# A change to a kernel

A Trainium2 kernel in raw Bass. Each change is traced through the code before it is run; then its result is given, and at the end why.

## The inputs

From the reference program:

~~~python
D_MODEL = 1024
BATCH = 1
SEQ = 1024
DEPTH = 2
DEC_BATCH = 8
DEC_SEQ = 8
PAST_LEN = 1024
PAGE_SIZE = 128
HEAD_DIM = 64
NSA_HEADS = 8
NSA_KV_HEADS = 2
NSA_GROUP = NSA_HEADS // NSA_KV_HEADS
NSA_WIDTH = NSA_HEADS * HEAD_DIM
KV_WIDTH = NSA_KV_HEADS * HEAD_DIM
NSA_COLS = NSA_WIDTH + 6 * KV_WIDTH + 3 * NSA_HEADS
RWKV_HEADS = 8
RWKV_WIDTH = RWKV_HEADS * HEAD_DIM
MIX_WIDTH = NSA_WIDTH + RWKV_WIDTH
DECAY_LORA = 64
ICLR_LORA = 64
GATE_LORA = 128
RW_COLS = 3 * RWKV_WIDTH + DECAY_LORA + ICLR_LORA + GATE_LORA
RW_SPLITS = (RWKV_WIDTH, RWKV_WIDTH + DECAY_LORA, 2 * RWKV_WIDTH + DECAY_LORA,
             3 * RWKV_WIDTH + DECAY_LORA, 3 * RWKV_WIDTH + DECAY_LORA + ICLR_LORA)
IN_COLS = NSA_COLS + RW_COLS
CMP_BLOCK = 32
CMP_STRIDE = 16
CMP_HIDDEN = 256
SEL_BLOCK = 64
SEL_TOPK = 8
N_LOCAL_BLOCKS = 2
WINDOW = 256
QUERY_BLOCK = 128
D_FF = 2752
CONV_WIDTH = 3
ROPE_THETA = 10000.0
NORM_EPS = 1e-6
GN_EPS = 64e-5
NEG_BIG = -1e30
~~~

The reference program's inputs, by name, type and shape:

~~~text
x_prompt: float32 [1, 1024, 1024]
x_sample: float32 [8, 8, 1024]
cache_kv: float32 [2, 80, 128, 4, 2, 64]
page_table: int32 [8, 8]
state_win: float32 [2, 8, 256, 2, 2, 64]
state_wkv: float32 [2, 8, 8, 64, 64]
state_shift: float32 [2, 8, 1792]
state_conv: float32 [2, 8, 2, 2752]
norm_mix: float32 [2, 1024]
w_in: float32 [2, 1024, 3096]
cmp_pe: float32 [2, 2, 32, 64]
cmp_w1: float32 [2, 2, 2048, 256]
cmp_w2: float32 [2, 2, 256, 64]
rw_mu: float32 [2, 1792]
rw_w0: float32 [2, 512]
rw_w_b: float32 [2, 64, 512]
rw_a0: float32 [2, 512]
rw_a_b: float32 [2, 64, 512]
rw_g_b: float32 [2, 128, 512]
rw_k_k: float32 [2, 512]
rw_k_a: float32 [2, 512]
rw_r_k: float32 [2, 8, 64]
rw_gn_w: float32 [2, 512]
rw_gn_b: float32 [2, 512]
w_out: float32 [2, 1024, 1024]
norm_ffn: float32 [2, 1024]
ffn_w_gate: float32 [2, 1024, 2752]
ffn_w_up: float32 [2, 1024, 2752]
ffn_conv_w: float32 [2, 3, 2752]
ffn_conv_b: float32 [2, 2752]
ffn_w_down: float32 [2, 2752, 1024]
norm_final: float32 [1024]
~~~

## The kernel

This version passes the check below. Parts that the changes do not touch are left out, as marked.

~~~python
from contextlib import ExitStack, contextmanager
import itertools
import math
import numpy as np
import concourse.bass as bass
from concourse import mybir
F32 = mybir.dt.float32
F32R = mybir.dt.float32r
I32 = mybir.dt.int32
ALU = mybir.AluOpType
ACT = mybir.ActivationFunctionType
AX = mybir.AxisListType
P = 128
# ... lines 14 to 17 left out
NB = 8
NQ = 8
NS = NB * NQ
NT = SEQ + NS
NTP = SEQ + P
TT = NTP // P
HD = 64
# ... lines 25 to 27 left out
FR = 14
FF = 22
# ... lines 30 to 33 left out
SCALE = HD ** -0.5
# ... lines 35 to 47 left out
def constants():
# ... lines 49 to 59 left out
    same = s[:, None] // NQ == (p % 64)[None, :] // NQ
# ... lines 61 to 70 left out
    r[SEQ::NQ] = 0
# ... lines 72 to 90 left out
    q = (np.arange(64) % NQ)[:, None]
# ... lines 92 to 101 left out
    put("seqt", np.tile((a[None, None, :] // NQ == np.arange(NB)[None, :, None]), (P, 1, 1)))
    put("seqp", (p % 64)[:, None] // NQ == np.arange(NB)[None, :])
    return c
def rope_tables():
    pos = np.arange(NTP)
    pos[SEQ:] = SEQ + (pos[SEQ:] - SEQ) % NQ
    inv = (np.float32(10000.0) ** (-np.arange(32, dtype=np.float32) / 32)).astype(np.float32)
    ang = pos.astype(np.float32)[:, None] * inv[None, :]
    return np.concatenate([np.cos(ang), np.sin(ang)], 1).astype(np.float32).reshape(TT, P, 64)
# ... lines 111 to 117 left out
def clear(sp, sems):
    nums = sorted(s.num for s in sems)
    first = nums[0]
    for n, after in zip(nums, nums[1:] + [None]):
        if after != n + 1:
            sp.sem_clear(range(first, n + 1))
            first = after
# ... lines 125 to 132 left out
_NUMBER = itertools.count()
class Scope(ExitStack):
# ... lines 135 to 137 left out
    def sb(self, name, shape, dt=F32, side=None):
        return self.enter_context(self.nc.sbuf_tensor(f"{name}_{next(_NUMBER)}", shape, dt, side=side))
    def place(self, base, tiles):
        out = []
        for name, shape in tiles:
            out.append(self.nc.alloc_sbuf_tensor_at(f"{name}_{next(_NUMBER)}", shape, F32, offset=base))
            base += math.prod(shape[1:]) * 4
        return out
    def shared(self, tiles):
        size = max(math.prod(shape[1:]) * 4 for _, shape, _ in tiles)
        self.sb("shared", [P, size // 4], F32, "right")
        return [self.nc.alloc_sbuf_tensor_at(f"{name}_{next(_NUMBER)}", shape, dt, offset=self.nc.sbuf_top) for name, shape, dt in tiles]
def ds(start, size):
    return bass.ds(start, size)
def bc(ap, n):
    return ap.unsqueeze(len(ap.shape)).to_broadcast([*ap.shape, n])
def mid(ap, n):
    return ap.unsqueeze(1).to_broadcast([ap.shape[0], n, ap.shape[1]])
def f32(ap):
    return ap.bitcast(F32)
CHUNK = 2
F_ORDER = (12, 0, 4, 1, 5, 2, 6, 3, 7, 8, 9, 10, 11, 13)
NSA_GROUPS = ((512, 256), (768, 256), (1024, 280), (0, 256), (256, 256))
NSA_STEPS = len(NSA_GROUPS) * TT + 2
UNITS = [(hp, g) for g in range(3) for hp in range(4)]
FEATURE_STEPS = 4 * len(UNITS)
AHEAD = 4
def alternate(nsa, features):
    done = 0
    for i in range(1, NSA_STEPS + 1):
        next(nsa)
        while done < FEATURE_STEPS and done * (NSA_STEPS - AHEAD) < FEATURE_STEPS * i:
            next(features)
            done += 1
    assert next(nsa, "end") == "end" and next(features, "end") == "end"
def projections(nc, ps, cst, cbuf, ptab, carried, l, first, first_in, qT, ksT, kwT, vs, vw, gate, wend, kcz, vcz, A, O, X):
    nf = len(F_ORDER)
    names = ("x_in0 x_in1 x_in2 x_in3 x_in4 g_in const_in in_misc w_in0 w_in1 w_in2 w_hi w_ready x_hi x_split squared acc_done summed sums_read rooted rs_ready rs9_ready rs9_scaled products "
             "raw_copied scaled edges mixed0 mixed raw_read sent0 sent1 shift_kept tanned "
             "n_done n_copied n_turned n_kept ta_done rotated gates_made kv_kept0 kv_kept1 kv_kept2 "
             "rk_in0 rk_in1 z_done gates_ready picked sq_ready sq_done spread cum_ready prev_ready decays ak_ready guarded kr_rooted recip_ready k_ready "
             "kkn_ready kka_ready out_ready pool_out f_kept rk_kept vec1 seed")
    with Scope(nc) as sc, stage(nc, names) as (
            block, x_in0, x_in1, x_in2, x_in3, x_in4, g_in, const_in, in_misc, w_in0, w_in1, w_in2, w_hi, w_ready, x_hi, x_split, squared, acc_done, summed, sums_read, rooted, rs_ready, rs9_ready, rs9_scaled, products,
            raw_copied, scaled, edges, mixed0, mixed, raw_read, sent0, sent1, shift_kept, tanned,
            n_done, n_copied, n_turned, n_kept, ta_done, rotated, gates_made, kv_kept0, kv_kept1, kv_kept2,
            rk_in0, rk_in1, z_done, gates_ready, picked, sq_ready, sq_done, spread, cum_ready, prev_ready, decays, ak_ready, guarded, kr_rooted, recip_ready, k_ready,
            kkn_ready, kka_ready, out_ready, pool_out, f_kept, rk_kept, vec1, seed):
        x_in, w_in, sent, kv_kept, rk_in = (x_in0, x_in1, x_in2, x_in3, x_in4), (w_in0, w_in1, w_in2), (sent0, sent1), (kv_kept0, kv_kept1, kv_kept2), (rk_in0, rk_in1)
        xh, xl, rs = carried
        sc.sb("pr_carried", [P, CARRIED])
        w_raw = sc.sb("pr_raw", [P, 3, KD * P])
        wh = sc.sb("pr_wh", [P, 2, KD * 280], F32R)
        wl = sc.sb("pr_wl", [P, 2, KD * 280], F32R)
        work = sc.sb("pr_work", [P, 4 * NT])
# ... lines 193 to 212 stand in the diff
        f_k2 = sc.sb("pr_k2", [P, U])
        kr = sc.sb("pr_kr", [P, U])
        pick = f_k2[:, 0:38]
        wide23 = sc.sb("pr_wide", [P, 2 * P])
        wide = (kcz[:, :], vcz[:, :], wide23[:, 0:P], wide23[:, P:2 * P])
        f_in = sc.sb("pr_in", [P, 2, 2, U])
        f_out = sc.sb("pr_out", [P, 6, 4, CH])
        sqk = f_out[:, :, :, :].rearrange("p c a t -> p (c a t)")[:, 0:NT]
        xr = (xm[:, 0, :], xm[:, 1, :], wa[:, :], sqk, f_in[:, :, :, :].rearrange("p u i t -> p (u i t)")[:, 0:NT])
        K_TILES = [F_ORDER.index(hp + 4) for hp in range(4)]
        SPANS = (0, 384, NT - 384)
        pieces = [(i, 0, KD) for i in range(nf)] + [(nf + n, k, 2) for n in range(len(NSA_GROUPS)) for k in range(0, KD, 2)]
        chunk0 = [KD // CHUNK * i for i in range(nf)] + [KD // CHUNK * nf + n for n in range(len(pieces) - nf + 1)]
        def raw_piece(j):
            i, k, kt = pieces[j]
            if i < nf:
                return w_raw[:, j % 3, :].rearrange("p (k m) -> p k m", k=KD)
            w = NSA_GROUPS[i - nf][1]
            return w_raw[:, j % 3, 0:2 * w].rearrange("p (k m) -> p k m", k=2)
        def weights(tile, i):
            w = P if i < nf else NSA_GROUPS[i - nf][1]
            return tile[:, i % 2, 0:KD * w].rearrange("p (k m) -> p k m", k=KD)
        sum_banks = (6, 7, 0) if l == 0 else (6, 7, 5)
        def tokens(t):
            return min(P, NT - t * P)
        def load_piece(sp, j):
            i, k, kt = pieces[j]
            if i < nf:
                w = A["w_rw"][l, F_ORDER[i]]
            else:
                c, width = NSA_GROUPS[i - nf]
                w = A["w_nsa"][l, k:k + 2, :, c:c + width].rearrange("k p m -> p k m")
            sp.dma_start(raw_piece(j), w).then_inc(w_in[j % 3], 16)
        def load_unit(sp, n):
            hp, grp = UNITS[n]
            o, w = GROUPS[grp]
            for i, f in enumerate((hp, hp + 4)):
                sp.dma_start(f_in[:, n % 2, i, 0:w], X["xmT"][f, :, o:o + w]).then_inc(rk_in[n % 2], 16)
        def store_unit(sp, n):
            hp, grp = UNITS[n]
            o, w = GROUPS[grp]
            c = o // CH
            sp.wait_ge(pool_out, 2 * n + 2)
            sp.dma_start(X["rk"][hp, :, o:o + w], f_rk[:, 0:w]).then_inc(rk_kept, 16)
            sp.wait_ge(out_ready, n + 1)
            sp.dma_start(X["arbk"][c:c + w // CH, :, hp].rearrange("c p n -> p c n"), f_out[:, 0:w // CH].rearrange("p c a t -> p c (a t)")).then_inc(f_kept, 16)
        def more_pieces(sp, j):
# ... lines 260 to 262 left out
        def nsa_sync(sp):
            for s in range(NSA_STEPS):
# ... lines 265 to 268 left out
                if 0 <= d < len(NSA_GROUPS) * TT:
# ... lines 270 to 272 left out
                    if n < 3:
                        sp.wait_ge(rotated, 2 * d + 2)
                        dst = O["kvrows"][l, rows, 256 * n:256 * n + 256] if n < 2 else X["winr"][rows, :]
                        if n == 0:
                            sp.dma_start(dst, kvt[0:m, d % 3, :]).then_inc(kv_kept[d % 3], 32)
                        else:
                            v = (vs, vw)[n - 1]
                            sp.dma_start(dst[:, 0:P], kvt[0:m, d % 3, 0:P]).then_inc(kv_kept[d % 3], 16)
# ... lines 281 to 299 left out
        def _(sp):
# ... lines 301 to 317 left out
            sp.dma_start(shi[:, :, :], A["shift_in"][l].rearrange("f p b -> p f b")).then_inc(in_misc, 16)
# ... lines 319 to 322 left out
            sp.dma_start(cs[:, :, :], A["rope"].rearrange("t p c -> p t c")).then_inc(in_misc, 16)
# ... lines 324 to 346 left out
            earbk, evT = first
# ... lines 348 to 356 left out
        def _(pool):
            def split_piece(j):
# ... lines 359 to 368 left out
                for c in range(kt // CHUNK):
# ... lines 370 to 372 left out
                    pool.tensor_tensor(lo[:, k, :], src[:, kr, :], f32(hi[:, k, :]), ALU.subtract).then_inc(w_ready, 1)
# ... lines 374 to 398 left out
        def nsa_tensor(pe):
            def turn(d):
# ... lines 401 to 405 left out
                pe.wait_ge(rotated, 2 * d + 2)
                if d >= TT + 2:
                    pe.wait_ge(n_kept, d - TT - 1)
                for i in range(1 if n < 3 else 2):
                    mm = pe.transpose(ps[:, b + i * P:b + i * P + m], kvt[0:m, d % 3, i * P:(i + 1) * P], cst["ident"][0:m, 0:m])
                mm.then_inc(n_turned, 1)
            for s in range(NSA_STEPS):
                if s < len(NSA_GROUPS) * TT:
# ... lines 414 to 418 left out
                    for k in range(KD):
                        if t == 0 and k % 2 == 0:
                            pe.wait_ge(w_ready, chunk0[nf] + 4 * n + k // 2 + 1)
                        for j, (x, y) in enumerate(((xh, wh), (xh, wl), (xl, wh))):
                            mm = pe.matmul(ps[0:m, b:b + w], x[:, k, t * P:t * P + m], weights(y, i)[:, k, :], start=(k == 0 and j == 0), stop=(k == KD - 1 and j == 2))
                    mm.then_inc(n_done, 1)
# ... lines 425 to 427 left out
        def features_tensor(pe):
            for n, (hp, grp) in enumerate(UNITS):
# ... lines 430 to 435 left out
                for half in range(2):
                    m = pe.matmul(ps[:, (5 + half) * BANK:(5 + half) * BANK + w], lora[64 * half:64 * half + 64, hp * P:(hp + 1) * P],
                                  wa[64 * half:64 * half + 64, o:o + w], start=True, stop=True)
# ... lines 439 to 499 left out
        def nsa_scalar(act):
# ... lines 501 to 513 left out
            for s in range(NSA_STEPS):
                if s < len(NSA_GROUPS) * TT:
# ... lines 516 to 521 left out
                    if s >= 3:
                        act.wait_ge(rotated, 2 * (s - 3) + 2)
                    if s >= TT + 3:
                        act.wait_ge(n_turned, s - TT - 2)
                    if n == 0 or n >= 3:
                        act.activation(kvt[0:m, s % 3, :], ps[0:m, b:b + 256], ACT.Copy, scale=scale).then_inc(n_copied, 1)
                    else:
# ... lines 529 to 532 left out
                        act.activation(kvt[0:m, s % 3, 0:P], ps[0:m, b:b + P], ACT.Copy, scale=scale).then_inc(n_copied, 1)
# ... lines 534 to 559 left out
                act.activation(f_w[:, 0:w], f_cum[:, 0:w], ACT.Exp, scale=-E05).then_inc(decays, 1)
                act.activation(f_wi[:, 0:w], f_cum[:, 0:w], ACT.Exp, scale=E05).then_inc(decays, 1)
                act.wait_ge(prev_ready, n + 1)
                act.activation(f_pw[:, 0:w], f_sw[:, 0:w], ACT.Exp, scale=-E05).then_inc(decays, 1)
                yield
                yield
        @block.scalar
        def _(act):
            def roots():
                act.wait_ge(sums_read, 1)
                act.activation(rs9[:, :], rs9[:, :], ACT.Sqrt)
                act.activation(rs[:, :], rs[:, :], ACT.Sqrt).then_inc(rooted, 1)
            if l == 0:
                act.wait_ge(g_in, 16)
                for k in range(KD):
                    act.wait_ge(x_in[k % 5], 16 * (k // 5 + 1))
                    act.activation(xh[:, k, :], xr[k % 5], ACT.Copy, scale=g[:, k:k + 1]).then_inc(x_hi, 1)
                    if k >= 2:
                        act.wait_ge(acc_done, k - 1)
                    act.activation(sq[:, k % 2, :], xr[k % 5], ACT.Square).then_inc(squared, 1)
                act.wait_ge(acc_done, KD - 1)
            else:
                roots()
            for i in range(nf):
                u, b = i % 2, 3 * (i % 2) * BANK
                act.wait_ge(products, i + 1)
                if i >= 2:
                    act.wait_ge(raw_read, i - 1)
                act.copy(raw[:, u, 1:385], ps[:, b:b + 384])
                act.copy(raw[:, u, 385:769], ps[:, b + BANK:b + BANK + 384])
                act.copy(raw[:, u, 769:1025], ps[:, b + 2 * BANK:b + 2 * BANK + 256])
                act.copy(rsm[:, u, :, 1:NQ + 1],
                         ps[:, b + 2 * BANK + 256:b + 2 * BANK + 320].rearrange("p (b q) -> p b q", b=NB)).then_inc(raw_copied, 1)
                if i == 0 and l == 0:
                    roots()
                if i - 1 in K_TILES:
                    q = K_TILES.index(i - 1)
                    act.wait_ge(in_misc, 96)
                    act.wait_ge(mixed, i)
                    if q:
                        act.wait_ge(sq_done, q)
                    act.activation(sqk, xm[:, (i - 1) % 2, :], ACT.Square, scale=vec[:, 2, q:q + 1]).then_inc(sq_ready, 1)
                if i == nf - 3:
                    act.wait_ge(guarded, 1)
                    act.activation(kr[0:96, :], kr[0:96, :], ACT.Sqrt).then_inc(kr_rooted, 1)
                if i == 3:
                    act.wait_ge(mixed, 1)
# ... lines 607 to 630 stand in the diff
                hp, grp = UNITS[n]
                o, w = GROUPS[grp]
                c = w // CH
                def parts(x):
                    return x[:, 0:w].rearrange("p (c t) -> p c t", t=CH)
                if grp < 2:
                    dve.tensor_copy(wend[:, hp, 6 * grp:6 * grp + 6], f_w[:, CH - 1:w:CH])
                else:
                    dve.tensor_copy(wend[:, hp, 12:NCH], f_w[:, CH - 1:256:CH])
                    dve.tensor_copy(wend[:, hp, NCH:NCH + NB], f_w[:, 256 + NQ - 1:w:NQ])
                dve.wait_ge(kka_ready, n + 1)
                for e in range(2):
                    hf = slice(64 * e, 64 * e + 64)
                    m = dve.tensor_tensor(f_out[hf, 0:c, 2 + e, :], parts(f_kk[n % 2])[hf], parts(f_wi)[hf], ALU.mult)
                m.then_inc(out_ready, 1)
            for n, (hp, grp) in enumerate(UNITS):
                o, w = GROUPS[grp]
                c = w // CH
                a, kk = f_a[n % 2][:, 0:w], f_kk[n % 2][:, 0:w]
                k_in = f_in[:, n % 2, 1, 0:w]
                zero = restart[:, 0:w] if grp < 2 else restart[:, 128:128 + w]
                def parts(x):
                    return x[:, 0:w].rearrange("p (c t) -> p c t", t=CH)
                if n:
                    removals(n - 1)
                yield
                dve.wait_ge(gates_ready, 2 * n + 1)
                dve.tensor_tensor_scan(f_cum[:, 0:w], zero, f_sw[:, 0:w], 0.0, ALU.mult, ALU.add).then_inc(cum_ready, 1)
                dve.wait_ge(cum_ready, n + 1)
                dve.tensor_tensor(f_sw[:, 0:w], f_cum[:, 0:w], f_sw[:, 0:w], ALU.subtract).then_inc(prev_ready, 1)
                yield
                dve.wait_ge(gates_ready, 2 * n + 2)
                if n:
                    dve.wait_ge(pool_out, 2 * n - 1)
                dve.tensor_scalar(f_k2[:, 0:w], a, vec[:, 3, hp:hp + 1], vk[:, hp:hp + 1], ALU.mult, ALU.add).then_inc(ak_ready, 1)
                dve.wait_ge(ak_ready, n + 1)
                dve.wait_ge(rk_in[n % 2], 32 * (n // 2 + 1))
                dve.tensor_tensor(f_k2[:, 0:w], f_k2[:, 0:w], k_in, ALU.mult).then_inc(k_ready, 1)
                yield
                dve.wait_ge(k_ready, n + 1)
                dve.wait_ge(spread, n + 1)
                dve.scalar_tensor_tensor(out=kk, in0=k_in, scalar=vec[:, 2, hp:hp + 1], in1=ps[:, 7 * BANK:7 * BANK + w], op0=ALU.mult, op1=ALU.mult).then_inc(kkn_ready, 1)
                dve.wait_ge(decays, 3 * n + 3)
                if n:
                    dve.wait_ge(f_kept, 16 * n)
                for e in range(2):
# ... lines 677 to 685 left out
        def _(dve):
            dve.memset(rs9[:, :], 1.0).then_inc(rs9_scaled, 1)
            dve.memset(pick[:, :], 0.0).then_inc(picked, 1)
            if l == 0:
                dve.wait_ge(g_in, 16)
                for k in range(KD):
                    dve.wait_ge(x_hi, k + 1)
                    dve.scalar_tensor_tensor(out=xl[:, k, :], in0=xr[k % 5], scalar=g[:, k:k + 1], in1=f32(xh[:, k, :]), op0=ALU.mult, op1=ALU.subtract).then_inc(x_split, 1)
# ... lines 694 to 718 left out
            for i, f in enumerate(F_ORDER):
# ... lines 720 to 726 left out
                rq = rsm[:, u, :, 1:NQ + 1]
                dve.tensor_tensor(raw[:, u, 1:SEQ + 1], raw[:, u, 1:SEQ + 1], rs[:, 0:SEQ], ALU.mult)
                dve.tensor_copy(rsm[:, u, :, 0], shi[:, f, :])
# ... lines 730 to 732 left out
                dve.tensor_copy(sho[:, f, 1:NB + 1], rsm[:, u, :, NQ]).then_inc(edges, 1)
                xs = to[:, SEQ:NT].rearrange("p (b q) -> p b q", b=NB)
                dve.tensor_tensor(to[:, 0:SEQ], raw[:, u, 0:SEQ], raw[:, u, 1:SEQ + 1], ALU.subtract)
                dve.tensor_tensor(xs, rsm[:, u, :, 0:NQ], rq, ALU.subtract).then_inc(mixed0, 1)
# ... lines 737 to 748 left out
                if 3 <= i < 7:
                    for at in (0, 32, 64):
                        hp = i - 3
                        m = dve.tensor_copy(wide[hp][at:at + 8, :].rearrange("p (h c) -> p h c", c=HD), bc(cst["ident"][at:at + 8, at + 2 * hp:at + 2 * hp + 2], HD))
# ... lines 753 to 759 left out
def turns(scan, sample, chunk):
    done = 0
    for i in range(1, SCAN_STEPS + 1):
        if i <= LEAD:
            next(chunk)
        next(scan)
        while done * (SCAN_STEPS - LEAD) < SAMPLE_STEPS * (i - LEAD):
            next(sample)
            done += 1
    assert next(scan, "end") == "end" and next(sample, "end") == "end" and next(chunk, "end") == "end"
def scan_with_samples(nc, ps, cst, l, first, first_in, early, early_in, rows_early_in, scan_kept, wend, kcz, vcz, qT, gate, ptab, A, O, X):
# ... lines 771 to 774 left out
    scan_names = ("rows_in0 rows_in1 masks_in zeroed gram turned masked at_ready ct_ready0 ct_ready1 x1_made0 x1_made1 x1_added0 x1_added1 rows_copied "
# ... lines 776 to 785 left out
    with Scope(nc) as sc, stage(nc, f"{scan_names} {sample_names} {chunk_names}") as (block, *sems):
# ... lines 787 to 790 left out
        (rows_in0, rows_in1, masks_in, zeroed, gram, turned, masked, at_ready, ct0, ct1, x1m0, x1m1, x1a0, x1a1, rows_copied,
# ... lines 792 to 801 left out
        base = nc.sbuf_base
# ... lines 803 to 808 left out
        earbk, evT = first
# ... lines 810 to 816 left out
        w2 = sc.sb("cp_w2", [P, 2, 2, HD])
# ... lines 818 to 823 left out
        XX = sc.sb("rc_XX", [P, 2, 2, 4, CH])
# ... lines 825 to 834 left out
        kn2 = sc.sb("sa_kn", [NQ, 2, 256])
        wn2 = sc.sb("sa_wn", [NQ, 2, 256])
        qs = sc.sb("sa_q", [P, NB, R4 * NQ])
# ... lines 838 to 840 left out
        vc = sc.sb("sa_vc", [64, 2, HD])
# ... lines 842 to 855 left out
        o2 = sc.sb("sa_o", [64, 2, HD])
# ... lines 857 to 870 left out
        def load_rows(sp, b):
# ... lines 872 to 880 left out
            sp.dma_start(kn2[:, u, :], kvrows[l, SEQ + b * NQ:SEQ + (b + 1) * NQ, 256:512]).then_inc(row_in[u], 16)
            sp.dma_start(wn2[:, u, :], winr[SEQ + b * NQ:SEQ + (b + 1) * NQ, :]).then_inc(row_in[u], 16)
# ... lines 883 to 1022 left out
        def chunk_vector(dve):
# ... lines 1024 to 1046 left out
            for n in range(1, LEVELS):
                yield
                x0, x1 = (eXX[:, j].rearrange("p h t -> p (h t)") for j in range(2))
                dve.wait_ge(e_z_done, n)
                dve.wait_ge(e_x_done, n)
                if n < LEVELS - 1:
                    dve.tensor_tensor(x1, x1, ps[:, BD + 256:BD + BANK], ALU.add).then_inc(e_x_added, 1)
                    dve.wait_ge(e_x_added, n)
                    dve.transpose(x0, x1).then_inc(e_x_done, 1)
                else:
                    dve.tensor_tensor(x1, x1, ps[:, BD + 256:BD + BANK], ALU.add).then_inc(e_x_done, 1)
# ... lines 1058 to 1098 left out
        def scan_tensor(pe):
            pe.wait_ge(zeroed, 1)
            for p in range(PAIRS):
                u = p % 2
                for s in range(2):
                    ab, tb, vb = 2 * s * BANK, (2 - 2 * s) * BANK, (3 - 2 * s) * BANK
# ... lines 1105 to 1124 left out
                    for h in range(4):
                        pe.transpose(ps[:, tb + h * P:tb + (h + 1) * P], arbk[:, u, s, h, 2:4, :].rearrange("p a t -> p (a t)"), cst["ident"])
# ... lines 1127 to 1130 left out
                    m.then_inc(turned, 1)
# ... lines 1132 to 1196 left out
        def scan_scalar(act):
            for p in range(PAIRS):
                for s in range(2):
                    tb, vb = (2 - 2 * s) * BANK, (3 - 2 * s) * BANK
                    act.wait_ge(turned, 2 * p + s + 1)
# ... lines 1202 to 1207 left out
                    act.copy(bkr[:, s, :, :], ps[:, tb:tb + BANK].rearrange("p (h t) -> p h t", h=4)).then_inc(rows_copied, 1)
# ... lines 1209 to 1263 left out
        def scan_vector(dve):
            for p in range(PAIRS):
# ... lines 1266 to 1281 left out
                for n in range(1, 6):
                    yield
                    for s in range(2):
                        o = (2 * s + 1) * BANK
                        x0, x1 = (XX[:, s, j].rearrange("p h t -> p (h t)") for j in range(2))
                        dve.wait_ge(z_done[s], 5 * p + n)
                        dve.wait_ge(x_done[s], 6 * p + n)
                        if n < 5:
                            dve.tensor_tensor(x1, x1, ps[:, o + 256:o + BANK], ALU.add).then_inc(x1_added[s], 1)
                            dve.wait_ge(x1_added[s], 4 * p + n)
                            dve.transpose(x0, x1).then_inc(x_done[s], 1)
                        else:
                            dve.tensor_tensor(x1, x1, ps[:, o + 256:o + BANK], ALU.add).then_inc(x_done[s], 1)
                    yield
                for s in range(2):
# ... lines 1297 to 1307 left out
                    dve.tensor_tensor(S[:, 1 - s], S[:, 1 - s], wend[:, :, 2 * p + s:2 * p + s + 1].to_broadcast([P, 4, 64]), ALU.mult).then_inc(s_ready, 1)
# ... lines 1309 to 1338 left out
        def sample_tensor(pe):
# ... lines 1340 to 1342 left out
            for c in range(NB + 1):
# ... lines 1344 to 1360 left out
                for kv in range(2):
                    for half in range(2):
                        b = (4 + 2 * kv + half) * BANK
                        for part in range(2):
                            if half == 0 and part == 0:
                                pe.wait_ge(k_even, 2 * c + kv + 1)
                                pe.wait_ge(k_odd, 2 * c + kv + 1)
                            for q in range(8 * part, 8 * part + 8):
                                m = pe.matmul(ps[:, b:b + 126], w1[:, kv, q, half * P:(half + 1) * P],
# ... lines 1370 to 1372 left out
                            if c == 0 and kv == 0 and half == 0 and part == 0:
# ... lines 1374 to 1377 left out
                            if (half, part) != (0, 1):
# ... lines 1379 to 1393 left out
                for g in range(2):
                    for half in range(2):
                        pe.matmul(ps[64 * g:64 * g + 64, BD:BD + 64], w2[:, 0, half, :], hid[:, 0, half, g, :], start=(half == 0), stop=(half == 1))
                for g in range(2):
                    vo = ps[0:64, BD + 64 + g * 64:BD + 128 + g * 64] if c < NB else ps[64 * g:64 * g + 64, BD + 64:BD + 128]
                    for half in range(2):
                        m = pe.matmul(vo, hid[:, 1, half, g, :], w2[:, 1, half, :], start=(half == 0), stop=(half == 1))
# ... lines 1401 to 1437 left out
                for n in range(2):
                    for g in range(2):
                        pe.matmul(oo[g], pwT[:, n, 32 * g:32 * g + 32], wk[:, n, P + g * HD:P + (g + 1) * HD], start=(n == 0), stop=False)
                for g in range(2):
                    m = pe.matmul(oo[g], pwT[0:8, 2, 32 * g:32 * g + 32], wn[:, P + g * HD:P + (g + 1) * HD], start=False, stop=True)
# ... lines 1443 to 1453 left out
                for n in range(8):
                    e, pp = n // 4, n % 4
                    for g in range(2):
                        pe.matmul(oo[g], pT[:, n, 32 * g:32 * g + 32], kvp[:, pp, e * 512 + 384 + g * HD:e * 512 + 384 + (g + 1) * HD], start=(n == 0), stop=False)
                for g in range(2):
                    m = pe.matmul(oo[g], pT[0:8, 8, 32 * g:32 * g + 32], kn[:, P + g * HD:P + (g + 1) * HD], start=False, stop=True)
# ... lines 1460 to 1524 left out
        def weigh(dve, first, last):
            for n in range(first, last):
# ... lines 1527 to 1533 left out
        def sample_vector(dve):
            step = Chain(dve, chain_sem)
# ... lines 1536 to 1545 left out
            step(dve.tensor_tensor(gv, gv, mid(K["hsel"], 3 * NB), ALU.mult))
            step(dve.tensor_reduce(gsel[:, :, :].rearrange("p b c -> p (b c)"), gv, AX.X, ALU.add))
            yield
            for c in range(NB + 1):
# ... lines 1550 to 1578 left out
                step(dve.tensor_reduce(st[:, 0:1], ps[0:64, BD + 256:BD + 319], AX.X, ALU.max))
# ... lines 1580 to 1587 left out
                step(dve.reciprocal(st[:, 3:4], st[:, 2:3]))
# ... lines 1589 to 1592 left out
                step(dve.tensor_reduce(im[:, :], pg[:, 1:69].rearrange("p (s c) -> p s c", c=4), AX.X, ALU.add))
# ... lines 1594 to 1598 left out
                step(dve.tensor_tensor(im2[:, 0, :], im2[:, 0, :], K["sadd"], ALU.add))
                step(dve.max(top[:, :], im2[:, 0, :]))
                yield
                step(dve.match_replace(left[:, 0, :], top[:, :], im2[:, 0, :], -3e38))
                step(dve.tensor_scalar(sel[:, :, :], left[:, :, :], -2e38, NEG, ALU.is_gt, ALU.mult))
# ... lines 1604 to 1610 left out
                step(dve.tensor_tensor_reduce(out=s_[:, 1024:1032], in0=s_[:, 1024:1032], in1=sel[:, 0, 16:17].to_broadcast([64, 8]), scale=-SCALE,
# ... lines 1612 to 1618 left out
                step(dve.reciprocal(st[:, 14:15], st[:, 13:14]))
                dve.tensor_tensor(st[:, 14:15], st[:, 14:15], gsel[:, c, 1:2], ALU.mult)
                step(dve.tensor_tensor(st[:, 7:8], st[:, 7:8], gsel[:, c, 2:3], ALU.mult))
# ... lines 1622 to 1627 left out
                step(dve.tensor_scalar(o, ps[0:64, BD + 448:BD + 512], gsel[:, c, 0:1], None, ALU.mult))
                step(dve.scalar_tensor_tensor(out=o, in0=ps[0:64, BC + 256:BC + 320], scalar=st[:, 7:8], in1=o, op0=ALU.mult, op1=ALU.add))
# ... lines 1630 to 1657 left out
        def _(sp):
# ... lines 1659 to 1689 left out
            sp.dma_start(O["win_s"][l, :, 0:256 - NQ, :], state_win[l, :, NQ:256, :]).then_inc(copied_out, 16)
            sp.dma_start(O["win_s"][l, :, 256 - NQ:256, :], winr[SEQ:NT, :].rearrange("(b q) n -> b q n", b=NB)).then_inc(copied_out, 16)
# ... lines 1692 to 1711 left out
class WeightRing:
# ... lines 1713 to 1719 left out
    def borrow(self, tiles):
        out, o = [], self.base
        for name, shape in tiles:
            out.append(self.nc.alloc_sbuf_tensor_at(f"{name}_{next(_NUMBER)}", shape, F32, offset=o))
            o += math.prod(shape[1:]) * 4
        assert o <= self.base + 4 * KD * P * 4
# ... lines 1726 to 1743 left out
def load_weights(sp, ring, l, j, A):
    kind, n, f0, kt = dense_products()[j]
    if kind == "both":
        for c, w in ((0, A["w_gate"]), (HD, A["w_up"])):
            sp.dma_start(ring.raw[:, j % ring.RAW, :, c:c + HD], w[l, n, :, :, 0:HD]).then_inc(ring.w_in[j % ring.RAW], 16)
# ... lines 1749 to 1755 left out
    elif f0 + kt == FF:
        for half in range(2):
            sp.dma_start(ring.raw[HD * half:HD * half + HD, j % ring.RAW, kt - 1, :], A["w_down"][l, n, 0:HD, FF - 1, :]).then_inc(ring.w_in[j % ring.RAW], 16)
# ... lines 1759 to 1767 left out
def key_chunks():
    items, jobs = [], 0
    for t in T_ORDER:
        for br in (1, 0):
            first = max(0, t - 2) if br else 0
            n = t + 1 - first
            parts = [(first, n)] if n <= 4 else [(first, (n + 1) // 2), (first + (n + 1) // 2, n // 2)]
# ... lines 1775 to 1782 left out
def blend(attention, compressed, output, first=False):
    done_c = done_o = 0
    for i in range(ATTENTION_STEPS):
        if first:
            next(attention)
            assert not 1 <= i <= len(ITEMS) or done_c >= 7 * (T_ORDER.index(ITEMS[i - 1][0]) + 1) or ITEMS[i - 1][2]
        for _ in range(2 if i < 6 else 1):
            if done_c < COMPRESSED_STEPS:
                next(compressed)
                done_c += 1
        while done_o * (ATTENTION_STEPS - 6 - OUTPUT_FROM) < OUTPUT_STEPS * min(i + 1 - OUTPUT_FROM, ATTENTION_STEPS - 6 - OUTPUT_FROM):
            next(output)
            done_o += 1
        if not first:
            next(attention)
        if 0 <= i < len(ITEMS):
            assert done_c >= 7 * (T_ORDER.index(ITEMS[i][0]) + 1) or ITEMS[i][2]
    assert next(attention, "end") == "end" and next(compressed, "end") == "end" and next(output, "end") == "end"
def prompt_mixing(nc, ps, cst, l, early, early_in, rows_early_in, scan_kept, home, ring, mixT, kcz, vcz, qT, ksT, kwT, vs, vw, gate, A, X):
    NI = len(ITEMS)
    attention_names = "scored masked maxed exped scaled normed turned copied valued summed chain_a"
# ... lines 1804 to 1806 left out
    with Scope(nc) as sc, stage(nc, f"{attention_names} {compressed_names} {output_names}") as (block, *sems):
        na, ncm = len(attention_names.split()), len(compressed_names.split())
        (scored, masked, maxed, exped, scaled, normed, turned, copied, valued, summed, chain_a) = sems[:na]
# ... lines 1810 to 1817 left out
        cs = sc.sb("cm_s", [P, BANK])
# ... lines 1819 to 1825 left out
        sc.sb("cm_apart", [P, (home + EARLY_AT - nc.sbuf_base) // 32 * 8])
        assert nc.sbuf_base == home + EARLY_AT
# ... lines 1828 to 1852 left out
        def heads(x):
# ... lines 1854 to 1857 left out
        def attention_tensor(pe):
# ... lines 1859 to 1876 left out
            def transposes(i):
                n = ITEMS[i][4]
                for g in range(2):
# ... lines 1880 to 1885 left out
                    m.then_inc(turned, 1)
# ... lines 1887 to 1909 left out
        def attention_scalar(act):
# ... lines 1911 to 1922 left out
            for i in range(-LAG, NI + 2):
# ... lines 1924 to 1930 left out
                if 0 <= i < NI:
                    w = ITEMS[i][4] * P
                    for g in range(2):
                        act.wait_ge(turned, 2 * i + g + 1)
# ... lines 1935 to 1938 left out
        def attention_vector(dve):
            step = Chain(dve, chain_a)
            def mask(i):
# ... lines 1942 to 1947 left out
                for g in range(2):
                    b = score_bank(i, g)
                    dve.wait_ge(scored, 2 * i + g + 1)
                    if i >= LAG:
                        dve.wait_ge(turned, 2 * (i - LAG) + g + 1)
# ... lines 1953 to 1963 left out
            def scale(e):
# ... lines 1965 to 1967 left out
                if c:
                    step(dve.tensor_tensor(x, x, sm[:, job % 6, 1, :], ALU.add))
# ... lines 1970 to 2008 left out
        def compressed_scalar(act):
            for k, t in enumerate(T_ORDER):
# ... lines 2011 to 2013 left out
                act.activation(cs[:, :], cs[:, :], ACT.Exp, scale=SCALE).then_inc(c_exp, 1)
# ... lines 2015 to 2021 left out
        def compressed_vector(dve):
            step = Chain(dve, chain_c)
            dve.memset(pgb[:, :, :], 0.0).then_inc(padded, 1)
            for k, t in enumerate(T_ORDER):
# ... lines 2026 to 2034 left out
                step(dve.tensor_tensor(heads(cs), heads(ps[:, CB:CB + BANK]), mid(K["cadd"][:, t * 64:(t + 1) * 64], HH), ALU.add))
                dve.tensor_reduce(m8[:, 0, :], heads(cs), AX.X, ALU.max).then_inc(c_max, 1)
# ... lines 2037 to 2039 left out
                step(dve.tensor_reduce(m8[:, 1, :], heads(cs), AX.X, ALU.add))
                step(dve.tensor_scalar(m8[:, 1, :], m8[:, 1, :], 1e-30, None, ALU.max))
                step(dve.reciprocal(m8[:, 1, :], m8[:, 1, :]))
                step(dve.tensor_scalar(m8[:, 1, :], m8[:, 1, :], K["cvalid"][:, t * 64:t * 64 + 1], None, ALU.mult))
                dve.tensor_tensor(heads(cs), heads(cs), bc(m8[:, 1, :], 64), ALU.mult).then_inc(p_ready, 1)
                yield
                dve.wait_ge(p_ready, k + 1)
                step(dve.tensor_reduce(pgb[:, :, 1:65], cs[:, :].rearrange("p (r g c) -> p g c r", r=R4, g=2), AX.X, ALU.add))
                step(dve.tensor_reduce(im[:, :, :], pgb[:, :, 1:65].rearrange("p g (s c) -> p g s c", c=4), AX.X, ALU.add))
                step(dve.tensor_tensor(im[:, :, :], im[:, :, :], pgb[:, :, 0:61:4], ALU.add))
                step(dve.tensor_tensor(im[:, :, :], im[:, :, :], mid(K["keep"][:, t * 16:(t + 1) * 16], 2), ALU.mult))
                step(dve.tensor_tensor(im[:, :, :], im[:, :, :], mid(K["add"][:, t * 16:(t + 1) * 16], 2), ALU.add))
# ... lines 2052 to 2061 left out
        def compressed_pool(pool):
            for k, t in enumerate(T_ORDER):
                yield
                pool.wait_ge(c_max, k + 1)
                pool.tensor_tensor(heads(cs), heads(cs), bc(m8[:, 0, :], 64), ALU.subtract).then_inc(c_sub, 1)
# ... lines 2067 to 2071 left out
                pool.tensor_tensor(heads(cg), heads(cs), bc(gate[:, t * 24:t * 24 + 8], 64), ALU.mult).then_inc(gated, 1)
# ... lines 2073 to 2157 left out
        def output_vector(dve):
            step = Chain(dve, chain_o)
            def scale(j):
                n = tokens(j)
                dve.tensor_tensor(heads(y[0:n, j, :]), heads(y[0:n, j, :]), bc(var[0:n, j, :], HD), ALU.mult).then_inc(scaled_y, 1)
            step(dve.memset(var[:, :, :], 1.0))
            for i in range(TT + 2):
                if i < TT:
                    n = tokens(i)
                    dve.wait_ge(y_in[i], 16)
                    step(dve.tensor_reduce(mean[0:n, i, :], heads(y[0:n, i, :]), AX.X, ALU.add))
                    dve.tensor_scalar(mean[0:n, i, :], mean[0:n, i, :], 1.0 / HD, None, ALU.mult).then_inc(mean_ready, 1)
                if 0 <= i - 2:
# ... lines 2171 to 2173 left out
                    dve.tensor_reduce(var[0:n, j, :], heads(sq[0:n, j % 2, :]), AX.X, ALU.add).then_inc(summed_y, 1)
                yield
            dve.wait_ge(summed_y, TT)
            dve.tensor_scalar(var[:, :, :], var[:, :, :], 1.0 / HD, 64e-5, ALU.mult, ALU.add).then_inc(var_ready, 1)
# ... lines 2178 to 2198 left out
        def output_pool(pool):
            step = Chain(pool, chain_p)
            def weigh(j, part):
                n = tokens(j)
                yj, vj = y[0:n, j, :], v[0:n, j % 2, :]
                if part == 1:
                    pool.wait_ge(scaled_y, j + 1)
                    step(pool.tensor_tensor(yj, yj, gn[0:n, 0, :], ALU.mult))
                    return
                if part == 2:
                    step(pool.tensor_tensor(yj, yj, gn[0:n, 1, :], ALU.add))
# ... lines 2210 to 2215 left out
                step(pool.tensor_tensor(heads(vj), heads(vj), bc(bonus[0:n, j, :], HD), ALU.mult))
            for i in range(TT + 2):
                if i < TT:
                    n = tokens(i)
                    pool.wait_ge(mean_ready, i + 1)
                    pool.tensor_tensor(heads(y[0:n, i, :]), heads(y[0:n, i, :]), bc(mean[0:n, i, :], HD), ALU.subtract).then_inc(centred, 1)
# ... lines 2222 to 2235 left out
        def _(sp):
# ... lines 2237 to 2246 left out
            for b in range(NB):
                for g in range(2):
                    sp.dma_start(os_[b * NQ:(b + 1) * NQ, :].rearrange("q (r g d) -> q r g d", r=R4, g=2)[:, :, g],
# ... lines 2250 to 2254 left out
        def _(pe):
            blend(attention_tensor(pe), compressed_tensor(pe), output_tensor(pe), first=True)
        @block.scalar
        def _(act):
            blend(attention_scalar(act), compressed_scalar(act), output_scalar(act), first=True)
        @block.vector
        def _(dve):
            blend(attention_vector(dve), compressed_vector(dve), output_vector(dve), first=True)
        @block.gpsimd
        def _(pool):
            blend(attention_pool(pool), compressed_pool(pool), output_pool(pool), first=True)
def dense_layer(nc, ps, cst, l, ring, mixT, mixl, home, carried, A, O, X):
# ... lines 2267 to 2273 left out
    with Scope(nc) as sc, stage(
# ... lines 2275 to 2281 left out
        gs = sc.sb("de_gs", [P, NB, NQ + 2])
# ... lines 2283 to 2287 left out
        before = sc.sb("de_before", [P, FF, NB, 2])
        co = sc.sb("de_co", [P, FF, NB + 1, 2])
        r9 = sc.sb("de_r9", [P, 16])[:, 0:TT]
        sc.sb("de_apart", [P, (home - nc.sbuf_base) // 32 * 8])
        assert nc.sbuf_base == home
# ... lines 2293 to 2299 left out
        def _(sp):
# ... lines 2301 to 2322 left out
            sp.dma_start(before[:, :, :, :], A["conv_in"][l].rearrange("f p b e -> p f b e")).then_inc(conv_in, 16)
# ... lines 2324 to 2343 left out
        def _(pool):
            for j, (kind, n, f0, kt) in enumerate(jobs):
# ... lines 2346 to 2349 left out
                for i in range(kt // CHUNK):
# ... lines 2351 to 2353 left out
                    pool.tensor_tensor(lo[:, k, :], raw[:, k, :], f32(hi[:, k, :]), ALU.subtract).then_inc(w_ready, 1)
        @block.tensor
        def _(pe):
# ... lines 2357 to 2388 left out
            if last:
# ... lines 2390 to 2396 left out
                for t in range(TT):
                    w = min(P, NT - t * P)
                    o = (5 + t // 3) * BANK + t % 3 * P
                    m = pe.transpose(ps[:, o:o + w], r9[0:w, t:t + 1].to_broadcast([w, P]), cst["ident"][0:w, 0:w])
                m.then_inc(spread, 1)
        @block.scalar
        def _(act):
# ... lines 2404 to 2406 left out
            for j, (kind, n, f0, kt) in enumerate(jobs):
# ... lines 2408 to 2448 left out
                elif kind in ("up", "both"):
                    rows, q = slice(0, HD if kind == "both" else P), FF_ORDER.index(n)
# ... lines 2451 to 2457 left out
        def _(dve):
            def square(n, done, x, gain):
                if x is not None:
                    dve.wait_ge(x_hi, done + n + 1)
                    dve.scalar_tensor_tensor(out=xl[:, n, :], in0=x, scalar=gain[:, n:n + 1], in1=f32(xh[:, n, :]), op0=ALU.mult, op1=ALU.subtract).then_inc(x_split, 1)
# ... lines 2463 to 2478 left out
            dve.memset(co[HD:P, FF - 1, :, :], 0.0)
            dve.memset(ge[:, 0:2], 0.0).then_inc(zeroed, 1)
            dve.memset(r9[:, :], 1.0).then_inc(zeroed, 1)
            for k in range(KD):
                dve.wait_ge(mix_hi, k + 1)
                dve.tensor_tensor(mixl[:, k, :], mixT[:, k, :], f32(mixh[:, k, :]), ALU.subtract).then_inc(mix_split, 1)
# ... lines 2485 to 2487 left out
            for j, (kind, n, f0, kt) in enumerate(jobs):
# ... lines 2489 to 2533 left out
                if kind in ("gate", "both"):
                    pr, q = slice(0, HD if kind == "both" else P), FF_ORDER.index(n)
# ... lines 2536 to 2540 left out
                    dve.tensor_tensor(gs[pr, :, 2:NQ + 2], ps[pr, b + 2 * BANK + 256:b + 2 * BANK + 320].rearrange("p (b q) -> p b q", b=NB),
# ... lines 2542 to 2545 left out
                    dve.tensor_copy(gs[pr, :, 0:2], before[pr, n]).then_inc(edges, 1)
                    dve.tensor_copy(co[pr, n, 0, :], ge[pr, SEQ:SEQ + 2])
                    dve.tensor_copy(co[pr, n, 1:NB + 1, :], gs[pr, :, NQ:NQ + 2]).then_inc(edges, 1)
# ... lines 2549 to 2552 left out
                    dve.tensor_scalar(csam, gs[pr, :, 0:NQ], taps[:, 0:1], taps[:, 3:4], ALU.mult, ALU.add).then_inc(conv0, 1)
                    dve.wait_ge(conv0, q + 1)
                    dve.scalar_tensor_tensor(out=c[pr, 0:SEQ], in0=ge[pr, 1:SEQ + 1], scalar=taps[:, 1:2], in1=c[pr, 0:SEQ], op0=ALU.mult, op1=ALU.add)
                    dve.scalar_tensor_tensor(out=csam, in0=gs[pr, :, 1:NQ + 1], scalar=taps[:, 1:2], in1=csam, op0=ALU.mult, op1=ALU.add).then_inc(conv1, 1)
                    dve.wait_ge(conv1, q + 1)
                    dve.scalar_tensor_tensor(out=c[pr, 0:SEQ], in0=ge[pr, 2:SEQ + 2], scalar=taps[:, 2:3], in1=c[pr, 0:SEQ], op0=ALU.mult, op1=ALU.add)
                    dve.scalar_tensor_tensor(out=csam, in0=gs[pr, :, 2:NQ + 2], scalar=taps[:, 2:3], in1=csam, op0=ALU.mult, op1=ALU.add).then_inc(conv_done, 1)
# ... lines 2560 to 2562 left out
                if kind in ("up", "both"):
                    pr, up = (slice(0, HD), slice(HD, P)) if kind == "both" else (slice(0, P), slice(0, P))
# ... lines 2565 to 2572 left out
                    dve.tensor_tensor(low, h[pr, :], f32(hh[pr, n - f0, :]), ALU.subtract).then_inc(h_split, 1)
# ... lines 2574 to 2577 left out
def ahead_of_mixing(nc, home):
    out, base = [], home + EARLY_AT
    for name, shape in (("cm_const", [P, MIX_WIDTH]), ("ro_rk", [P, 4, NT]), ("ro_ga", [P, NT]), ("ro_rk8", [P, 4, 8])):
        out.append(nc.alloc_sbuf_tensor_at(name, shape, F32, offset=base))
        base += math.prod(shape[1:]) * 4
    assert base <= home + EARLY_AT + 8192 * 4
    return out
def ahead_of_scan(nc, home):
    arbk = nc.alloc_sbuf_tensor_at("sc_arbk", [P, 4, 4, CH], F32, offset=home)
    vT = nc.alloc_sbuf_tensor_at("sc_vT", [P, 4, CH], F32, offset=home + 16 * CH * 4)
# ... lines 2588 to 2593 left out
def between_layers(nc, home):
    size = KD * NT * 4
    xh, xl = (nc.alloc_sbuf_tensor_at(n, [P, KD, NT], F32R, offset=home + i * size) for i, n in enumerate(("xh", "xl")))
    return xh, xl, nc.alloc_sbuf_tensor_at("rs", [P, NT], F32, offset=home + 2 * size)
def trunk(nc, A, O, X):
    with ExitStack() as top:
# ... lines 2600 to 2605 left out
        for l in range(L):
            with Scope(nc) as mixed:
# ... lines 2608 to 2614 left out
                if l == 0:
                    home = nc.sbuf_base
                    carried = between_layers(nc, home)
                    early = ahead_of_mixing(nc, home)
                    first = ahead_of_scan(nc, home)
                projections(nc, ps, cst, cbuf, ptab, carried, l, first, first_in, qT, ksT, kwT, vs, vw, gate, wend, kcz, vcz, A, O, X)
                scan_with_samples(nc, ps, cst, l, first, first_in, early, early_in, rows_early_in, scan_kept, wend, kcz, vcz, qT, gate, ptab, A, O, X)
# ... lines 2622 to 2634 left out
def layout(i):
# ... lines 2636 to 2645 left out
    a["w_rw"] = c(w[:, :, 1304 + RPERM].reshape(L, KD, P, FR, P).transpose(0, 3, 2, 1, 4))
    a["mu"] = tiles(i["rw_mu"][:, RPERM], FR)
    a["shift_in"] = c(i["state_shift"][:, :, RPERM].reshape(L, NB, FR, P).transpose(0, 2, 3, 1))
# ... lines 2649 to 2656 left out
    a["wkv_in"] = c(i["state_wkv"].reshape(L, NB, 4, 2, HD, HD).transpose(0, 3, 5, 2, 1, 4).reshape(L, P, 4, NB, HD))
    a["w1"] = c(i["cmp_w1"].reshape(L, 2, 16, P, 256).transpose(0, 1, 3, 2, 4))
    a["w2"] = c(i["cmp_w2"].reshape(L, 2, 2, P, HD).transpose(0, 1, 3, 2, 4))
# ... lines 2660 to 2680 left out
OUTS = {"yT": (KD, P, NT), "kvrows": (L, NTP, 512), "win_p": (L, 256, 256), "win_s": (L, NB, 256, 256),
        "wkv": (L, P, 4, NB + 1, HD), "shift": (L, FR, P, NB + 1), "conv": (L, FF, P, 2 * (NB + 1))}
SCRATCH = {"xres": (KD, P, NT), "winr": (NTP, 256), "xmT": (FR, P, NT), "arbk": (NCH + 1, P, 4, 4 * CH),
           "rk": (4, P, NT), "yr": (NT, 512), "vr": (NT, 512), "gs": (NS, 24), "os": (NB, 64, HD)}
# ... lines 2685 to 2689 left out
def unlay(o):
# ... lines 2691 to 2693 left out
    wkv = o["wkv"].reshape(L, 2, HD, 4, NB + 1, HD).transpose(0, 4, 3, 1, 5, 2).reshape(L, NB + 1, HH, HD, HD)
    sh = o["shift"].reshape(L, FR * P, NB + 1)[:, rp].transpose(0, 2, 1)
    cv = o["conv"].reshape(L, FF * P, NB + 1, 2)[:, :2752].transpose(0, 2, 3, 1)
    c = np.ascontiguousarray
    return (c(y[:SEQ].reshape(1, SEQ, D)), c(y[SEQ:].reshape(NB, NQ, D)),
            c(kv[:, :SEQ].reshape(L, 1, SEQ, 4, 2, HD)), c(kv[:, SEQ:NT].reshape(L, NB, NQ, 4, 2, HD)),
            o["win_p"].reshape(L, 1, 256, 2, 2, HD), o["win_s"].reshape(L, NB, 256, 2, 2, HD),
# ... lines 2701 to 2709 left out
~~~

## The check

Each version is built for the chip and then run in the instruction-level simulator with its race detector on. The run must end, and the outputs must be finite and agree with the reference within bounds. A version can fail by a data race, a semaphore race, a deadlock, NaN or inf, wrong values, a read of memory that it has not written, or a refusal by the build. The simulator fills memory that was never written with NaN and refuses most reads of bytes that still belong to an earlier tile.

## Change 1, to the kernel above

~~~diff
--- before.py
+++ after.py
@@ -193,20 +193,23 @@
         raw = work[:, 0:2 * NT].rearrange("p (u t) -> p u t", u=2)
         xm = work[:, 2 * NT:4 * NT].rearrange("p (u t) -> p u t", u=2)
         sq = raw
-        rsm = sc.sb("pr_rsm", [P, 2, NB, NQ + 1])
         rs9 = sc.sb("pr_rs9", [P, TT])
         wa = sc.sb("pr_wa", [P, NT])
         g = sc.sb("pr_g", [P, KD])
         mu = sc.sb("pr_mu", [P, FR])
-        shi = sc.sb("pr_shi", [P, FR, NB])
         sho = sc.sb("pr_sho", [P, FR, NB + 1])
         lora = sc.sb("pr_lora", [P, 4 * P])
         vec = sc.sb("pr_vec", [P, 4, 4])
         vk = sc.sb("pr_vk", [P, 4])
         restart = sc.sb("pr_restart", [P, 448])
-        cs = sc.sb("pr_cs", [P, TT, 64])
+        before, edge = TT * 32, 2 * NB * (NQ + 1)
+        turns_of = sc.sb("pr_turns", [P, before + TT * 64 + 4 * P])
+        o = before - FR * NB
+        rsm = turns_of[:, o - edge:o].rearrange("p (u b q) -> p u b q", u=2, b=NB)
+        shi = turns_of[:, o:before].rearrange("p (f b) -> p f b", b=NB)
+        cs = turns_of[:, before:before + TT * 64].rearrange("p (t c) -> p t c", c=64)
+        tb = turns_of[:, before + TT * 64:].rearrange("p (i c) -> p i c", i=4)
         kvt = sc.sb("pr_kvt", [P, 3, 256])
-        tb = sc.sb("pr_tb", [P, 4, P])
         U = 384
         f_sw, f_cum, f_w, f_wi, f_pw, f_a0, f_a1, f_kk0, f_kk1, f_rk = (work[:, n * U:(n + 1) * U] for n in range(10))
         f_a, f_kk = (f_a0, f_a1), (f_kk0, f_kk1)
@@ -607,24 +610,28 @@
                     act.activation(wa[0:64, :], wa[0:64, :], ACT.Tanh).then_inc(tanned, 1)
             alternate(nsa_scalar(act), features_scalar(act))
         def nsa_vector(dve):
+            minus_sin = turns_of[:, 0:before].rearrange("p (t c) -> p t c", c=32)
+            dve.tensor_scalar(minus_sin, cs[:, :, 32:64], -1.0, None, ALU.mult).then_inc(ta_done, 1)
             for s in range(NSA_STEPS):
                 if s < len(NSA_GROUPS) * TT:
                     n, t = divmod(s, TT)
                     m, heads = tokens(t), 2 if n < 3 else 4
-                    cos, sin = (cs[0:m, t, c:c + 32].unsqueeze(1).to_broadcast([m, heads, 32]) for c in (0, 32))
-                    x = kvt[0:m, s % 3, 0:heads * HD].rearrange("p (h e d) -> p h e d", h=heads, e=2)
-                    x1, x2 = x[:, :, 0, :], x[:, :, 1, :]
-                    ta, tc, td, te = (tb[0:m, i, 0:heads * 32].rearrange("p (h d) -> p h d", h=heads) for i in range(4))
+                    step = before + 32 * t
+                    cos_sin = cs[0:m, t, :].rearrange("p (e d) -> p e d", e=2)
+                    sin_cos = turns_of[0:m, 32 * t:32 * t + 2 * step].rearrange("p (e d) -> p e d", e=2)[:, :, 0:32]
+                    x = kvt[0:m, s % 3, 0:heads * HD].rearrange("p (h e d) -> p e h d", h=heads, e=2)
+                    first, second = (tb[0:m, 2 * i:2 * i + 2, 0:heads * 32].rearrange("p e (h d) -> p e h d", h=heads) for i in range(2))
                     dve.wait_ge(n_copied, s + 1)
                     if s:
                         dve.wait_ge(rotated, 2 * s)
-                    dve.tensor_tensor(ta, x1, cos, ALU.mult)
-                    dve.tensor_tensor(tc, x2, sin, ALU.mult)
-                    dve.tensor_tensor(td, x2, cos, ALU.mult)
-                    dve.tensor_tensor(te, x1, sin, ALU.mult).then_inc(ta_done, 1)
-                    dve.wait_ge(ta_done, s + 1)
-                    dve.tensor_tensor(x1, ta, tc, ALU.subtract).then_inc(rotated, 1)
-                    dve.tensor_tensor(x2, td, te, ALU.add).then_inc(rotated, 1)
+                    else:
+                        dve.wait_ge(ta_done, 1)
+                    for half, turned, table in ((0, first, cos_sin), (1, second, sin_cos)):
+                        mm = dve.tensor_tensor(turned, x[:, half].unsqueeze(1).to_broadcast([m, 2, heads, 32]),
+                                               table.unsqueeze(2).to_broadcast([m, 2, heads, 32]), ALU.mult)
+                    mm.then_inc(ta_done, 1)
+                    dve.wait_ge(ta_done, s + 2)
+                    dve.tensor_tensor(x, first, second, ALU.add).then_inc(rotated, 2)
                 yield
         def features_vector(dve):
             def removals(n):
~~~

### Trace

1. The diff, hunk by hunk.
- Hunk 1: `rsm`, `shi`, `cs` and `tb` stop being separate SBUF tensors and become column ranges of one tensor `turns_of`. New constants are `before`, `edge` and `o`.
- Hunk 2: `nsa_vector` gains a `tensor_scalar` that writes `minus_sin` and increments `ta_done`. Four multiplies become two 4-D broadcast multiplies. The two rotations become one add with `then_inc(rotated, 2)`. The `ta_done` wait becomes `s + 2`, and a wait `ta_done >= 1` is added at s = 0. PSUM banks are untouched.

2. Layout, in fp32 columns. SEQ = 1024, NT = 1088, NTP = 1152, TT = 9. So `before` = 288, `edge` = 2·8·9 = 144 and `o` = 288 − 112 = 176.
- `rsm` = [32, 176), `shi` = [176, 288), `cs` = [288, 864), `tb` = [864, 1376). The width is 288 + 576 + 512 = 1376.
- The old tensors summed to 144 + 112 + 576 + 512 = 1344, so growth is 128 bytes a partition.
- `minus_sin` = [0, 288) covers `rsm` and `shi`. That alias is the first thing to test.

3. Does the name `o` clobber anything? The printed closures that use it (`load_unit`, `store_unit`, `removals`, the feature loop) assign their own with `o, w = GROUPS[grp]`. The names `first, second` are locals of `nsa_vector`, so `earbk, evT = first` in the sync block still sees the parameter.

4. `sin_cos` indices.
- t = 0: step = 288, slice [0, 576). Half e = 0 starts at 0, which is `minus_sin[0]`. Half e = 1 starts at 288, which is cos of tile 0.
- t = 4: step = 416, slice [128, 960). e = 1 starts at 544 = 288 + 64·4.
- t = 8: step = 544, slice [256, 1344). e = 1 starts at 800 = 288 + 64·8, and 1344 ≤ 1376.
After `[:, :, 0:32]` only the two 32-column runs are addressed. The step of 544 elements stays inside the row of 1376 and far below the 16-bit limit.

5. The arithmetic. `x` is now ordered p e h d, so `x[:, 0]` = x1 and `x[:, 1]` = x2.
- `first` = [x1·cos, x1·sin] and `second` = [x2·(−sin), x2·cos].
- The sum is [x1 cos − x2 sin, x1 sin + x2 cos], written in e order into `x`. The old lines gave `x1 = ta − tc` and `x2 = td + te`, the same values. Negating by −1.0 is exact.
- `first` uses `tb` rows 0 and 1 and `second` rows 2 and 3, each 128 wide. With heads = 4 that is 4·32 = 128 columns, which fits.

6. Who reads `rsm` and `shi` last, and is the new write ordered behind them? The DVE loop over `F_ORDER` holds `tensor_copy(rsm[:, u, :, 0], shi[:, f, :])`, `tensor_copy(sho[...], rsm[:, u, :, NQ]).then_inc(edges, 1)` and `tensor_tensor(xs, rsm[...], rq, subtract).then_inc(mixed0, 1)`.
- The `minus_sin` write has no wait of its own in front of it.
- The call of `alternate(nsa_vector...)` on DVE and most of the end of that loop (lines 737 to 748 and 753 to 759) are left out. By the scalar block's shape the call follows the loop.
- The conv chain in `dense_layer` waits on `conv0` after incrementing it. The printed `mixed0` increment sits last in its group in the same way, before the instruction that consumes `to` and `xs`, but its wait is not printed.
- The accesses are earlier reads and earlier DVE writes on the same queue, followed by a write. The Trainium skill, "PSUM — Partial Sum Buffer", states that the VectorE queue is strict FIFO. This orders issue; it does not by itself prove completion.
- The printed lines show no other engine's access left open here. Whether a wait on `mixed0` at 14 precedes the write depends on lines left out.

7. ScalarE's writes into `rsm`. `act.copy(rsm[:, u, :, 1:NQ + 1], ...)` increments `raw_copied`, the last time at i = 13. DVE consumes `rq` from that copy in trip 13. The wait belongs in lines 720 to 726, which are left out. That consumer precedes `nsa_vector` on the DVE queue, and ScalarE writes no `rsm` after trip 13.

8. The read of `cs` now comes before `wait_ge(n_copied, 1)`. `cs` and `shi` are both loaded with `then_inc(in_misc, 16)`. ScalarE waits `in_misc >= 96`, six DMAs, before its squares. DVE reads `shi` and `mu` in its loop and so needs `in_misc` itself; that wait is among lines left out. ScalarE's wait happens at i = 3 (K tile 4 is at index 2 of `F_ORDER`), and later `raw_copied` increments carry that order to DVE. `cs` has therefore landed before the new read, provided 96 is the full count.

9. First writers under the new name.
- Columns [0, 32) are first written by `minus_sin` and read only after `ta_done >= 1`.
- `cs` is filled in all 128 partitions from `rope`, shape (TT, P, 64), so the full-partition negate reads written bytes.
- `tb` rows are written by the multiplies over `0:m` and read over `0:m`; at t = 8, m = 64.
- `turns_of` is allocated afresh for each layer, and its DMAs refill `shi` and `cs`.

10. `ta_done`, with 45 working steps.
- The negate brings it to 1. At s = 0 the wait on 1 passes, the second multiply brings it to 2, and the wait is on 2.
- At s = 20 it reaches 22 with a wait on 22. At s = 44 it reaches 46 with a wait on 46.
- One engine increments, and each wait directly follows its increment. The Trainium skill, "VectorE: DVE Perf Modes", warns that a same-engine read after write needs a semaphore; both such reads here have one.
- The increment sits on the second multiply only. The old code likewise covered four multiplies with the last one, and the printed waits keep that structure.

11. `rotated`. It now moves 0, 2, 4, up to 90. The printed waits are all even: `2 * d + 2` on SyncE and TensorE, `2 * (s - 3) + 2` on ScalarE and `2 * s` on DVE. Each is met by exactly one increment. The wait `rotated >= 2 * s` also holds the next multiplies off `tb` until the previous add has read it. `kvt[s % 3]` is read after `n_copied >= s + 1`. An increment of 2 on a compute instruction is new; the Trainium skill's front page lists 1 for compute semaphores, which leaves a small chance of a refusal.

12. Operand legality. Every operand is fp32 in SBUF, starts at partition 0 and has three free dims. In the multiplies, in0 steps (0, 64, 1) and the table (32 or step, 0, 1). In the add, the output steps (32, 64, 1) and the inputs (128, 32, 1). Both inputs start in quadrant 0, so no cross-quadrant pair arises. The add's output `x` does not overlap `first` or `second`.

13. Weighing. Indices, values and semaphore counts close on printed lines. The riskiest new access is the `minus_sin` write over `rsm` and `shi`. It follows the last reader, the subtract that carries `then_inc(mixed0, 1)`, on the same queue, and its readers are closed by `dve.wait_ge(ta_done, 1)`. A race there is possible only if unprinted waits fall short. A refusal of the increment of 2 ranks lower. The forecast is a pass.

Verdict before the run: it passes the check (chance of passing: 72 in 100).

### Result

The version passed the check. It also gave the right result on a Trainium2 chip.

## Why change 1 passed

A near version read memory that it had not written, or went out of bounds:

~~~text
RuntimeError: Attempt to read data for sbuf tensor pr_turns_27_59 (id: 44) accessed memory that's potentially conflicting with
  - pr_cs_26 (line 139, 
~~~

From that version to this one:

~~~diff
--- before.py
+++ after.py
@@ -203,13 +203,12 @@
         vk = sc.sb("pr_vk", [P, 4])
         restart = sc.sb("pr_restart", [P, 448])
-        turn_at, before = nc.sbuf_base, TT * 32
-        sc.sb("pr_apart", [P, before - 2 * NB * (NQ + 1) - FR * NB])
-        rsm = sc.sb("pr_rsm", [P, 2, NB, NQ + 1])
-        shi = sc.sb("pr_shi", [P, FR, NB])
-        assert nc.sbuf_base == turn_at + before * 4
-        cs = sc.sb("pr_cs", [P, TT, 64])
-        turns_of = nc.alloc_sbuf_tensor_at(f"pr_turns_{next(_NUMBER)}", [P, (TT - 1) * 32 + 2 * (before + (TT - 1) * 32)], F32, offset=turn_at)
+        before, edge = TT * 32, 2 * NB * (NQ + 1)
+        turns_of = sc.sb("pr_turns", [P, before + TT * 64 + 4 * P])
+        o = before - FR * NB
+        rsm = turns_of[:, o - edge:o].rearrange("p (u b q) -> p u b q", u=2, b=NB)
+        shi = turns_of[:, o:before].rearrange("p (f b) -> p f b", b=NB)
+        cs = turns_of[:, before:before + TT * 64].rearrange("p (t c) -> p t c", c=64)
+        tb = turns_of[:, before + TT * 64:].rearrange("p (i c) -> p i c", i=4)
         kvt = sc.sb("pr_kvt", [P, 3, 256])
-        tb = sc.sb("pr_tb", [P, 4, P])
         U = 384
         f_sw, f_cum, f_w, f_wi, f_pw, f_a0, f_a1, f_kk0, f_kk1, f_rk = (work[:, n * U:(n + 1) * U] for n in range(10))
~~~

The weakest spot is `sin_cos`, one access pattern that spans two tables. Half e = 0 reads `minus_sin` at column 32·t, and half e = 1 reads the cosines at 288 + 64·t (288 at t = 0, 800 at t = 8). The cosines are written by the `rope` DMA into `cs`.

The deciding rule comes from the check and the message, not from a skill page: the simulator refuses most reads, under one tensor's name, of bytes that belong to another. The line `cs = turns_of[:, before:before + TT * 64]` satisfies it. The DMA now writes `pr_turns` itself, so both halves are read under the name that wrote them.

In the near version `cs` was its own tensor `pr_cs`, and `turns_of` was laid over it with `alloc_sbuf_tensor_at(..., offset=turn_at)`. The message names that pair, `pr_turns_27_59` against `pr_cs_26`. The refused read is likely the cosine half of `sin_cos`, since `cos_sin` there goes through `cs`. Its assert put `cs` at the same 288 columns past the start, so a chip would likely have read the right bytes (not run).

The negate's result is held by `dve.wait_ge(ta_done, 1)`. The Trainium skill's page "Trainium Kernel Development and Optimization" says compute semaphores increment by 1, yet `then_inc(rotated, 2)` built and gave the right result on the chip.

The trace in hindsight. Step 9 decided it, by asking who writes each range under the new name; step 4's indices recount correctly. Step 13 ranked the `rsm`/`shi` overwrite riskiest, while the near version broke on the `cs` name.

Step 10, "each wait directly follows its increment": at s = 0 `wait_ge(n_copied, s + 1)` stands between the negate and `wait_ge(ta_done, 1)`. Step 12, "three free dims" for every operand: the negate's operands have two, t and c. Step 3's list of the printed closures that use `o` misses `features_tensor`: it prints `o:o + w`, and its assignment is among the lines left out.

Steps 6, 7 and 8 rested on left-out waits, and step 8 assumed that 96 is the full `in_misc` count. Step 13's "last reader" holds for the printed lines only, since lines 737 to 748 of that loop are left out. The result settles two doubts: the race detector reported nothing on that overwrite, and the increment of 2 was accepted.

To carry over. When a change makes one access pattern stride across two SBUF tables, check that both are views of the tensor being read and were written under its name. An overlay placed with `alloc_sbuf_tensor_at` over a separately loaded tensor was refused by the simulator at the read.
